# A change to a kernel

A Trainium2 kernel in raw Bass. Each change is traced through the code before it is run; then its result is given, and at the end why.

## The inputs

From the reference program:

~~~python
D_MODEL = 1024
BATCH = 1
SEQ = 256
DEPTH = 2
ATT_HEADS = 4
ATT_HEAD_DIM = 64
ATT_WIDTH = ATT_HEADS * ATT_HEAD_DIM
DILATED_PATTERNS = ((128, 1), (512, 4), (2048, 16))
POOL_WINDOWS = (2, 4, 8, 16)
POOL_GROUP_DIM = 64
POOL_WIDTH = len(POOL_WINDOWS) * POOL_GROUP_DIM
DN_HEADS = 4
DN_HEAD_DIM = 128
DN_WIDTH = DN_HEADS * DN_HEAD_DIM
DN_CONV = 4
DN_CHUNK = 64
MIX_WIDTH = ATT_WIDTH + POOL_WIDTH + DN_WIDTH
IN_SPLITS = (ATT_WIDTH, ATT_WIDTH, ATT_WIDTH, POOL_WIDTH,
             DN_WIDTH, DN_WIDTH, DN_WIDTH, DN_WIDTH, DN_HEADS, DN_HEADS)
IN_WIDTH = sum(IN_SPLITS)
D_FF = 2816
ROPE_THETA = 10000.0
EPS = 1e-6
kernel_name = "hybrid_dilated_pool_deltanet_macaron"
_drawn_inputs = setup_inputs
def setup_inputs(seed: int = 0) -> dict:
    key = jax.random.key(seed)
    ks = jax.random.split(key, 24)
    nrm = lambda kk, shape, fan_in: jax.random.normal(kk, shape, jnp.float32) * (fan_in ** -0.5)
    gain = lambda kk, shape: 1.0 + 0.05 * jax.random.normal(kk, shape, jnp.float32)
    L = DEPTH
    x = jax.random.normal(ks[0], (BATCH, SEQ, D_MODEL), jnp.float32)
    positions = jnp.broadcast_to(jnp.arange(SEQ, dtype=jnp.int32), (BATCH, SEQ))
    dt = jnp.exp(jax.random.uniform(ks[12], (L, DN_HEADS), jnp.float32,
                                    math.log(1e-3), math.log(1e-1)))
    dt_bias = dt + jnp.log(-jnp.expm1(-dt))
    a_log = jnp.log(jax.random.uniform(ks[11], (L, DN_HEADS), jnp.float32, 1.0, 16.0))
    return {
        "x": x,
        "positions": positions,
        "ffn1_norm": gain(ks[1], (L, D_MODEL)),
        "ffn1_w_gate": nrm(ks[2], (L, D_MODEL, D_FF), D_MODEL),
        "ffn1_w_up": nrm(ks[3], (L, D_MODEL, D_FF), D_MODEL),
        "ffn1_w_down": nrm(ks[4], (L, D_FF, D_MODEL), D_FF),
        "mix_norm": gain(ks[5], (L, D_MODEL)),
        "w_in": nrm(ks[6], (L, D_MODEL, IN_WIDTH), D_MODEL),
        "pool_w": nrm(ks[7], (L, len(POOL_WINDOWS), POOL_GROUP_DIM, POOL_GROUP_DIM), POOL_GROUP_DIM),
        "pool_scale": gain(ks[8], (L, POOL_WIDTH)),
        "dn_conv_w": nrm(ks[9], (L, DN_CONV, 3 * DN_WIDTH), DN_CONV),
        "dn_a_log": a_log,
        "dn_dt_bias": dt_bias,
        "dn_out_norm": gain(ks[13], (L, DN_HEAD_DIM)),
        "w_out": nrm(ks[14], (L, MIX_WIDTH, D_MODEL), MIX_WIDTH),
        "ffn2_norm": gain(ks[15], (L, D_MODEL)),
        "ffn2_w_gate": nrm(ks[16], (L, D_MODEL, D_FF), D_MODEL),
        "ffn2_w_up": nrm(ks[17], (L, D_MODEL, D_FF), D_MODEL),
        "ffn2_w_down": nrm(ks[18], (L, D_FF, D_MODEL), D_FF),
        "final_norm": gain(ks[19], (D_MODEL,)),
    }
def setup_inputs(seed=0):
    import zlib
    import numpy as np
    out = dict(_drawn_inputs(seed))
    spreads = {}
    factors = {}
    for name, (base, spread) in spreads.items():
        noise = np.random.default_rng([zlib.crc32(name.encode()), seed]).standard_normal(out[name].shape)
        drawn = base * np.exp(spread * noise) if base else spread * noise
        out[name] = jnp.asarray(drawn.astype(out[name].dtype))
    for name, factor in factors.items():
        out[name] = (out[name] * factor).astype(out[name].dtype)
    return out
~~~

## The kernel

This version passes the check below. Parts that the changes do not touch are left out, as marked.

~~~python
# ... lines 1 to 3 stand in the diff
from concourse import mybir
F32 = mybir.dt.float32
F32R = mybir.dt.float32r
I32 = mybir.dt.int32
ALU = mybir.AluOpType
ACT = mybir.ActivationFunctionType
AX = mybir.AxisListType
P = 128
D_MODEL = 1024
SEQ = 256
DEPTH = 2
D_FF = 2816
EPS = 1e-6
HALVES = SEQ // P
KT = D_MODEL // P
TILES = D_FF // P
NW = 512
ATT_HEADS, ATT_DIM = 4, 64
# ... lines 22 to 25 left out
DN_HEADS = 4
DN_SCALE = 128 ** -0.5
# ... lines 28 to 32 left out
SLOTS = 6
IN_PIECES = ([("qk", h, j) for h in range(DN_HEADS) for j in range(2)] + [("gates", 0, 0)]
             + [("v", h, 0) for h in range(DN_HEADS)] + [("z", h, 0) for h in range(DN_HEADS)])
N_IN_B = len(IN_PIECES)
ATT_PIECES = 2 * ATT_HEADS * ATT_DIM * 2 // P
# ... lines 38 to 44 stand in the diff
FFN_PIECES = 3 * TILES
# ... lines 46 to 51 left out
def tap_row(i):
    return (i % 2) * DN_HEADS + i // 2 if i < 2 * DN_HEADS else i
def mix_occupant(i):
    for q in range(i - 1, -1, -1):
# ... lines 56 to 61 stand in the diff
C_FIRST = C_FREQ + ATT_DIM // 2
# ... lines 63 to 69 left out
C_END = C_POOL + len(POOL_WINDOWS) * (SEQ + P)
R_CONV = 0
R_PSCALE = R_CONV + TAPS * 3 * DN_HEADS
R_ONORM = R_PSCALE + 2
R_END = R_ONORM + 1
# ... lines 75 to 94 left out
        at = C_POOL + g * (SEQ + P)
        c[:, at:at + SEQ] = m[:P]
        c[:, at + SEQ:at + SEQ + P] = m[P:, P:]
    half = ATT_DIM // 2
# ... lines 99 to 102 left out
    def __init__(self, sem, per_layer, start=0):
        self.sem, self.per_layer, self.start = sem, per_layer, start
    def at(self, layer, n):
        return self.sem, layer * self.per_layer + n + self.start
def build(nc, x, positions, ffn1_norm, ffn1_w_gate, ffn1_w_up, ffn1_w_down, mix_norm, w_in, pool_w,
# ... lines 108 to 110 left out
    with ctx:
        def sb(name, shape, dt=F32):
            return ctx.enter_context(nc.sbuf_tensor(name, shape, dt))
        def signal(name, per_layer=0, start=0):
            return Signal(ctx.enter_context(nc.semaphore(name)), per_layer, start)
        cst = sb("cst", [P, C_END])
        xr = sb("xr", [P, HALVES, D_MODEL])
# ... lines 118 to 124 left out
        gact = sb("gact", [P, 2, SEQ])
# ... lines 126 to 132 stand in the diff
        dt_all = sb("dt_all", [P, DEPTH, DN_HEADS])
# ... lines 134 to 152 stand in the diff
        LT = sb("LT", [P, UNITS, P])
# ... lines 154 to 170 left out
        ga = sb("ga", [P, 20, 16])
        O, Vn = grow, LT
# ... lines 173 to 178 stand in the diff
        tbank = [bank[4], bank[5], bank[6], bank[7]]
        ident = cst[:, C_IDENT:C_IDENT + P]
# ... lines 181 to 184 left out
        consts_in = signal("consts_in")
        x_in = [signal(f"x_in{c}") for c in range(HALVES)]
        masks_in = signal("masks_in")
        rows_in = signal("rows_in")
# ... lines 189 to 197 stand in the diff
        hi_cast = signal("hi_cast", LAYER_PIECES)
# ... lines 199 to 210 stand in the diff
        gates_done = signal("gates_done", 2 * TILES, 2)
        ups_done = signal("ups_done", 2 * TILES, 2)
        downs_done = signal("downs_done", 2 * TILES, 2)
        silu_done = signal("silu_done", 2 * TILES, 2)
        mul_done = signal("mul_done", 2 * TILES, 2)
        ah_done = signal("ah_done", 2 * TILES, 2)
        al_done = signal("al_done", 2 * TILES, 2)
        acc_half = signal("acc_half", 3)
# ... lines 219 to 226 left out
        sumsq = signal("sumsq", 4)
        ln2 = signal("ln2", 4)
        inv_done = signal("inv_done", 4)
        normed = signal("normed", 4)
# ... lines 231 to 305 left out
        def cols(ap, layer, first, width=P):
# ... lines 307 to 311 left out
        def _(sp):
            for c in range(HALVES):
# ... lines 314 to 320 stand in the diff
                sp.dma_start(dst, src).then_inc(landed[s].sem, 16)
            def load_tile(layer, f, t, par):
# ... lines 323 to 370 left out
            sp.wait_ge(out_ready.sem, 1)
            sp.dma_start(out[0, 0:P, :], big[:, 0, :]).then_inc(out_written.sem, 16)
            sp.wait_ge(out_ready.sem, 2)
            sp.dma_start(out[0, P:SEQ, :], big[:, 1, :]).then_inc(out_written.sem, 16)
            sp.wait_ge(out_written.sem, 32)
# ... lines 376 to 382 stand in the diff
                    u = LT[:, 4 * c:4 * c + 4, :]
# ... lines 384 to 386 left out
                for c in range(HALVES):
# ... lines 388 to 398 left out
                    h = ATT_DIM // 2
                    nc.gpsimd.tensor_tensor(o8[:, :, 0:h], o8[:, :, 0:h], t8[:, :, h:],
# ... lines 401 to 406 stand in the diff
                pe.sem_inc(s.sem, n)
            pe.wait_ge(consts_in.sem, 16)
            pe.wait_ge(rows_in.sem, 16 * 3)
            for l in range(DEPTH):
                nc.tensor.transpose(bank[0][:, l * P:l * P + R_END], prm_rows[:, l, :],
                                    cst[0:R_END, C_IDENT:C_IDENT + R_END]).then_inc(prm_turned.sem, 1)
            def three(outp, lh, ll, rh, rl, start, stop):
                nc.tensor.matmul(outp, lh, rh, start=start, stop=False)
                nc.tensor.matmul(outp, lh, rl, start=False, stop=False)
# ... lines 416 to 426 stand in the diff
                    m = three(outp, piece(Wh, s)[:, k, :], piece(Wl, s)[:, k, :], Xh[:, k, :], Xl[:, k, :],
                              k == 0, k == KT - 1)
                return m
            def gate_up(layer, f, t, par):
                T = t + f * TILES
                pe.wait_ge(*lo_cast.at(layer, t * 3 + (FFN_BASE[f] + 1)))
                pe.wait_ge(*silu_done.at(layer, T - 1))
                column_piece(gbank[par][:, 0:SEQ], 3 * par).then_inc(gates_done.sem, 1)
# ... lines 435 to 449 left out
            def ffn(layer, f):
                pe.wait_ge(*xl_done.at(layer, 8 * f + 4))
                gate_up(layer, f, 0, 0)
                gate_up(layer, f, 1, 1)
                down(layer, f, 0, 0, first=True)
                with pe.Fori(0, TILES // 2 - 1) as g:
                    gate_up(layer, f, g * 2 + 2, 0)
                    down(layer, f, g * 2 + 1, 1)
                    gate_up(layer, f, g * 2 + 3, 1)
                    down(layer, f, g * 2 + 2, 0)
                down(layer, f, TILES - 1, 1, last=True)
            def mixer(layer):
# ... lines 462 to 467 stand in the diff
# ... lines 468 to 735 left out
        def landed_use(layer, f, t_use, s):
            before = 0 if f == 0 else SLOT_USES_FFN + SLOT_USES_MIX[s]
            return landed[s].sem, layer * landed[s].per_layer + (t_use * 16) + 16 * (before + 1)
# ... lines 739 to 745 stand in the diff
                return proj, q + 1 if q < 8 else q
# ... lines 747 to 752 stand in the diff
                return nc.scalar.activation(Wh[:, s, :], raw[:, s, :], ACT.Copy).then_inc(hi_cast.sem, 1)
            def hi_mix(layer, i):
                s = MIX_SLOTS[i]
                act.wait_ge(landed[s].sem, layer * landed[s].per_layer
                            + 16 * (SLOT_USES_FFN + MIX_SLOTS[:i].count(s) + 1))
# ... lines 758 to 782 stand in the diff
                        act.wait_ge(*turned.at(layer, 4 * n + 2 * c + b + 1))
# ... lines 784 to 790 stand in the diff
                    if next_use is not None:
# ... lines 792 to 797 stand in the diff
                cast(0, gates_done)
                cast(1, ups_done)
                act.wait_ge(*mul_done.at(layer, T + 1))
# ... lines 801 to 812 stand in the diff
                def conv_dst(i):
                    return QK[:, i // 2, i % 2, :] if i < 8 else VT[:, i - 8, :]
                def conv_first(i):
                    col = R_CONV + 3 * 3 * DN_HEADS + tap_row(i)
                    act.wait_ge(*proj.at(layer, i + 1))
                    nc.scalar.activation(conv_dst(i), pieces[i][:, 0:SEQ], ACT.Copy,
                                         scale=prm[:, col:col + 1]).then_inc(conv1.sem, 1)
# ... lines 820 to 822 left out
                def square(h):
                    act.wait_ge(*conv_act.at(layer, 2 * h + 2))
                    if h >= 3:
# ... lines 826 to 840 stand in the diff
# ... lines 841 to 850 left out
                conv_first(8)
# ... lines 852 to 868 stand in the diff
                for c in range(HALVES):
# ... lines 870 to 875 stand in the diff
# ... lines 876 to 878 left out
                hi_mix(layer, 17)
# ... lines 880 to 885 stand in the diff
# ... lines 886 to 976 left out
# ... lines 977 to 983 stand in the diff
                          pool_scale.rearrange("l (r c) -> r l c", c=P)).then_inc(rows_in.sem, 16)
            act.dma_start(prm_rows[R_ONORM:R_END, :, :],
                          dn_out_norm.rearrange("(a l) c -> a l c", a=1)).then_inc(rows_in.sem, 16)
            act.dma_start(dt_all[:, :, :].rearrange("p l h -> p (l h)"),
                          dn_dt_bias.rearrange("l h -> (l h)").partition_broadcast(P)).then_inc(small_in.sem, 16)
            act.dma_start(al_all[:, :, :].rearrange("p l h -> p (l h)"),
                          dn_a_log.rearrange("l h -> (l h)").partition_broadcast(P)).then_inc(small_in.sem, 16)
            for l in range(DEPTH):
                for a in range(2):
# ... lines 993 to 1017 stand in the diff
            def lo(s):
                return nc.vector.tensor_tensor(Wl[:, s, :], raw[:, s, :], Wh[:, s, :].bitcast(F32),
                                               ALU.subtract).then_inc(lo_cast.sem, 1)
            def lo_piece(layer, index, s):
                dve.wait_ge(*hi_cast.at(layer, index + 1))
# ... lines 1023 to 1047 stand in the diff
                        dve.wait_ge(*xh_done.at(layer, 4 * n + 2 * c + b + 1))
                        t = slice(c * P, (c + 1) * P)
# ... lines 1050 to 1062 stand in the diff
                nc.vector.tensor_tensor(hid[:, par, :], ubank[par][:, 0:SEQ], gact[:, par, :],
                                        ALU.mult).then_inc(mul_done.sem, 1)
                cast(1)
                dve.wait_ge(*ah_done.at(layer, T + 1))
# ... lines 1067 to 1088 stand in the diff
                    dst = QK[:, i // 2, i % 2, :] if i < 8 else VT[:, i - 8, :]
# ... lines 1090 to 1100 left out
                def small(op):
                    count[0] += 1
                    op.then_inc(gstep.sem, 1)
                    dve.wait_ge(*gstep.at(layer, count[0]))
# ... lines 1105 to 1107 left out
                def row(n):
                    return ga[:, n, 0:8].rearrange("p (c e) -> p c e", c=2)
                def per_head(n):
                    return ga[:, n, 0:4].unsqueeze(1).broadcast_to([P, 2, 4])
# ... lines 1112 to 1131 left out
                small(nc.vector.tensor_tensor(row(13), row(12), e, ALU.mult))
                dve.wait_ge(*gln.at(layer, 1))
# ... lines 1134 to 1140 stand in the diff
                                        ALU.mult).then_inc(tri_g.sem, 1)
                conv_rest(9)
# ... lines 1143 to 1150 stand in the diff
                conv_rest(10)
# ... lines 1152 to 1290 left out
                for c in range(HALVES):
                    dve.wait_ge(*y_hi.at(layer, c + 1))
                    nc.vector.tensor_tensor(Xl[:, 4:8, c * P:(c + 1) * P], Yf[:, 4 * c:4 * c + 4, :],
# ... lines 1294 to 1372 stand in the diff
def kernel(**inputs):
    import concourse.bacc as bacc
# ... lines 1375 to 1384 left out
~~~

## The check

Each version is built for the chip and then run in the instruction-level simulator with its race detector on. The run must end, and the outputs must be finite and agree with the reference within bounds. A version can fail by a data race, a semaphore race, a deadlock, NaN or inf, wrong values, a read of memory that it has not written, or a refusal by the build. The simulator fills memory that was never written with NaN and refuses most reads of bytes that still belong to an earlier tile.

## Change 1, to the kernel above

~~~diff
--- before.py
+++ after.py
@@ -1,3 +1,4 @@
+import math
 from contextlib import ExitStack
 import numpy as np
 import concourse.bass as bass
@@ -38,7 +39,8 @@
 ATT_GROUPS = [(0, 3), (3, 3), (6, 2)]
 OUT_PIECES = KT
 MIX_SLOTS = ([i % SLOTS for i in range(N_IN_B)] + [i % SLOTS for i in range(ATT_PIECES)]
-             + [(4 + i) % SLOTS for i in range(OUT_PIECES)])
+             + [2, 3, 4, 5, 0, 1, 3, 4])
+assert len(MIX_SLOTS) == N_IN_B + ATT_PIECES + OUT_PIECES
 FIRST_ATT = N_IN_B
 FIRST_OUT = N_IN_B + ATT_PIECES
 MIX_PIECES = len(MIX_SLOTS)
@@ -56,6 +58,7 @@
         if MIX_SLOTS[q] == MIX_SLOTS[i]:
             return q
     return -1
+LN_EXP, SILU = "natural_log_exp_and_others", "silu_and_others"
 LEVELS = (2, 4, 8, 16, 32, 64)
 C_IDENT = 0
 C_FREQ = C_IDENT + P
@@ -126,7 +129,7 @@
         hid = sb("hid", [P, 2, SEQ])
         norm_w = sb("norm_w", [P, D_MODEL])
         stat = sb("stat", [P, HALVES, 8])
-        bias = sb("bias", [P, 2])
+        bias = sb("bias", [P, 1])
         prm_rows = sb("prm_rows", [R_END, DEPTH, P])
         prm_all = sb("prm_all", [P, DEPTH, R_END])
         prm = sb("prm", [P, R_END])
@@ -134,19 +137,22 @@
         al_all = sb("al_all", [P, DEPTH, DN_HEADS])
         pos_i = sb("pos_i", [P, HALVES], I32)
         pos_f = sb("pos_f", [P, HALVES])
-        cosd = sb("cosd", [P, HALVES, ATT_DIM])
-        sind = sb("sind", [P, HALVES, ATT_DIM])
+        trig = sb("trig", [P, 2, HALVES, ATT_DIM])
+        sind, cosd = trig[:, 0, :, :], trig[:, 1, :, :]
+        diag = sb("diag", [P, HALVES, P])
         QK = sb("QK", [P, DN_HEADS, 2, SEQ])
         VT = sb("VT", [P, DN_HEADS, SEQ])
         SZ = sb("SZ", [P, DN_HEADS, SEQ])
         early = sb("early", [P, 10 * 256])
         sq = early[:, 0:1536].rearrange("p (b t) -> p b t", b=3)
         inv = early[:, 1536:2560].rearrange("p (b t) -> p b t", b=2)
+        def inv_of(h):
+            return inv[:, h, :] if h < 2 else sq[:, h - 1, :]
         V = early[:, 0:1024].rearrange("p (u d) -> p u d", u=UNITS)
         Kn = early[:, 1024:1536].rearrange("p (h d) -> p h d", h=DN_HEADS)
         Vd = early[:, 1536:2048].rearrange("p (h d) -> p h d", h=DN_HEADS)
         St = early[:, 2048:2560].rearrange("p (h d) -> p h d", h=DN_HEADS)
-        ang = early[:, 0:768].rearrange("p (n t) -> p n t", n=6)
+        ang = early[:, 0:6 * SEQ].rearrange("p (n t) -> p n t", n=6)
         big = sb("big", [P, HALVES, D_MODEL])
         dec = sb("dec", [P, UNITS, P])
         grow = sb("grow", [P, UNITS, P])
@@ -173,6 +179,7 @@
         Dsq = qkr[:, 0, :]
         R1, QS = Dm[:, 0:4, :], Dm[:, 4:8, :]
         Yf = PM
+        squares = hid[:, :, :].rearrange("p a t -> p (a t)")
         bank = [ctx.enter_context(nc.psum_tensor(f"bank{i}", [P, NW], F32)) for i in range(8)]
         acc = [[bank[0], bank[1]], [bank[2], bank[3]]]
         gbank, ubank = [bank[4], bank[6]], [bank[5], bank[7]]
@@ -189,9 +196,8 @@
         small_in = signal("small_in")
         zeroed = signal("zeroed")
         prm_turned = signal("prm_turned")
-        prologue = signal("prologue")
-        pro_step = signal("pro_step")
-        trig = signal("trig")
+        pos_in = signal("pos_in")
+        trig_step = signal("trig_step")
         out_ready = signal("out_ready")
         out_written = signal("out_written")
         landed = [signal(f"landed{s}", 16 * SLOT_USES[s]) for s in range(SLOTS)]
@@ -199,12 +205,15 @@
         lo_cast = signal("lo_cast", LAYER_PIECES, SLOTS)
         out_used = signal("out_used", OUT_PIECES)
         norm_w_in = signal("norm_w_in", 16 * 3)
-        x_new = signal("x_new", 12, 0)
-        ss_done = signal("ss_done", 6)
+        x_new = signal("x_new", 12)
+        ss_done = signal("ss_done", 12)
+        var_done = signal("var_done", 6)
         ln_done = signal("ln_done", 6)
         rs_done = signal("rs_done", 6)
-        newton = signal("newton", 24)
-        rows_normed = signal("rows_normed", 6, 2)
+        newton = signal("newton", 12)
+        diag_done = signal("diag_done", 6)
+        xw_pool = signal("xw_pool", 9, 3)
+        xw_dve = signal("xw_dve", 3, 1)
         turned = signal("turned", 12)
         xh_done = signal("xh_done", 12)
         xl_done = signal("xl_done", 12)
@@ -314,7 +323,8 @@
                 sp.dma_start(xr[:, c, :], x[0, c * P:(c + 1) * P, :]).then_inc(x_in[c].sem, 16)
             sp.dma_start(cst[:, 0:C_FIRST], consts[:, 0:C_FIRST]).then_inc(consts_in.sem, 16)
             def load_norm(layer, n, src):
-                sp.wait_ge(*rows_normed.at(layer, 2 * n))
+                sp.wait_ge(*xw_pool.at(layer, 3 * n))
+                sp.wait_ge(*xw_dve.at(layer, n))
                 sp.dma_start(norm_w[:, :], src.partition_broadcast(P)).then_inc(norm_w_in.sem, 16)
             def load(layer, index, s, src, dst):
                 sp.wait_ge(*lo_cast.at(layer, index - SLOTS + 1))
@@ -376,7 +386,61 @@
         @block.gpsimd
         def _(pool):
             one = pool.to_reg(1.0)
+            pool.sem_inc(xw_pool.sem, 3)
+            n_step = [0]
+            def step(op):
+                n_step[0] += 1
+                op.then_inc(trig_step.sem, 1)
+                pool.wait_ge(trig_step.sem, n_step[0])
+            both = ang[:, 0, :]
+            turns, tmp, square, poly = ang[:, 1, :], ang[:, 2, :], ang[:, 3, :], ang[:, 4, :]
+            pool.wait_ge(pos_in.sem, 16)
+            pool.wait_ge(consts_in.sem, 16)
+            step(nc.gpsimd.tensor_copy(pos_f[:, :], pos_i[:, :]))
+            half = ATT_DIM // 2
+            freq = cst[:, C_FREQ:C_FREQ + half].unsqueeze(1).broadcast_to([P, 2, half])
+            for i in range(2):
+                for c in range(HALVES):
+                    th = both[:, (2 * i + c) * ATT_DIM:(2 * i + c + 1) * ATT_DIM].rearrange("p (a e) -> p a e", a=2)
+                    step(nc.gpsimd.tensor_scalar(th, freq, pos_f[:, c:c + 1], None, ALU.mult))
+            TURN = 2 * np.pi
+            parts = [6.28125, 0.0, 0.0]
+            parts[1] = float(np.round((TURN - parts[0]) * 2 ** 20) / 2 ** 20)
+            parts[2] = TURN - parts[0] - parts[1]
+            rounder = 1.5 * 2 ** 23
+            for i, quarter in enumerate((0.0, 0.25)):
+                h = slice(i * SEQ // 2, (i + 1) * SEQ // 2)
+                step(nc.gpsimd.tensor_scalar(turns[:, h], both[:, h], 1.0 / TURN, quarter, ALU.mult, ALU.add))
+            step(nc.gpsimd.tensor_scalar(turns, turns, rounder, None, ALU.add))
+            step(nc.gpsimd.tensor_scalar(turns, turns, -rounder, None, ALU.add))
+            for part in parts:
+                step(nc.gpsimd.tensor_scalar(tmp, turns, -part, None, ALU.mult))
+                step(nc.gpsimd.tensor_tensor(both, both, tmp, ALU.add))
+            step(nc.gpsimd.tensor_scalar(both[:, SEQ // 2:], both[:, SEQ // 2:], TURN / 4, None, ALU.add))
+            pi_parts = (float(np.float32(np.pi)), float(np.pi - np.float32(np.pi)))
+            for sign, pick in ((1.0, ALU.min), (-1.0, ALU.max)):
+                step(nc.gpsimd.tensor_scalar(tmp, both, -1.0, sign * pi_parts[0], ALU.mult, ALU.add))
+                step(nc.gpsimd.tensor_scalar(tmp, tmp, sign * pi_parts[1], None, ALU.add))
+                step(nc.gpsimd.tensor_tensor(both, both, tmp, pick))
+            step(nc.gpsimd.tensor_tensor(square, both, both, ALU.mult))
+            series = [(-1.0) ** k / math.factorial(2 * k + 1) for k in range(8)]
+            step(nc.gpsimd.tensor_scalar(poly, square, series[7], series[6], ALU.mult, ALU.add))
+            for k in range(5, 0, -1):
+                step(nc.gpsimd.tensor_tensor(poly, poly, square, ALU.mult))
+                step(nc.gpsimd.tensor_scalar(poly, poly, series[k], None, ALU.add))
+            step(nc.gpsimd.tensor_tensor(poly, poly, square, ALU.mult))
+            step(nc.gpsimd.tensor_tensor(poly, poly, both, ALU.mult))
+            step(nc.gpsimd.tensor_tensor(trig[:, :, :, :].rearrange("p i c e -> p (i c e)"), both, poly, ALU.add))
+            def weigh_rows(layer, n):
+                for i in range(3):
+                    c, b = divmod(i, 2)
+                    q = slice(b * NW, (b + 1) * NW)
+                    pool.wait_ge(*norm_w_in.at(layer, 16 * (n + 1)))
+                    pool.wait_ge(*x_new.at(layer, 4 * n + i + 1))
+                    nc.gpsimd.tensor_tensor(big[:, c, q], xr[:, c, q], norm_w[:, q], ALU.mult).then_inc(xw_pool.sem, 1)
             with pool.Fori(0, DEPTH) as layer:
+                weigh_rows(layer, 0)
+                weigh_rows(layer, 1)
                 for c in range(HALVES):
                     pool.wait_ge(*lt_raw.at(layer, 2 * c + 2))
                     pool.sem_inc(lt_seen.sem, 1)
@@ -401,6 +465,8 @@
                                             ALU.subtract).then_inc(roped.sem, 1)
                     nc.gpsimd.tensor_tensor(o8[:, :, h:], o8[:, :, h:], t8[:, :, 0:h],
                                             ALU.add).then_inc(roped.sem, 1)
+                weigh_rows(layer, 2)
+            weigh_rows(DEPTH, 0)
         @block.tensor
         def _(pe):
             for s, n in ((gates_done, 2), (ups_done, 2), (downs_done, 2)):
@@ -416,11 +482,16 @@
                 return nc.tensor.matmul(outp, ll, rh, start=False, stop=stop)
             def turn_rows(layer, n):
                 for c in range(HALVES):
-                    pe.wait_ge(*rows_normed.at(layer, 2 * n + c + 1))
+                    pe.wait_ge(*diag_done.at(layer, 2 * n + c + 1))
                     for b in range(2):
+                        if c == 1 and b == 1:
+                            pe.wait_ge(*xw_dve.at(layer, n + 1))
+                        else:
+                            pe.wait_ge(*xw_pool.at(layer, 3 * n + 2 * c + b + 1))
                         for k in range(4):
-                            m = nc.tensor.transpose(tbank[2 * c + b][:, k * P:(k + 1) * P],
-                                                    big[:, c, (4 * b + k) * P:(4 * b + k + 1) * P], ident)
+                            m = nc.tensor.matmul(tbank[2 * c + b][:, k * P:(k + 1) * P],
+                                                 big[:, c, (4 * b + k) * P:(4 * b + k + 1) * P], diag[:, c, :],
+                                                 start=True, stop=True)
                         m.then_inc(turned.sem, 1)
             def column_piece(outp, s):
                 for k in range(KT):
@@ -462,6 +533,7 @@
                 def split(i):
                     pe.wait_ge(*lo_cast.at(layer, MIX_BASE + i + 1))
                 pe.wait_ge(*xl_done.at(layer, 8))
+                pe.wait_ge(masks_in.sem, 16)
                 for i in range(8):
                     split(i)
                     column_piece(bank[i][:, 0:SEQ], MIX_SLOTS[i]).then_inc(proj.sem, 1)
@@ -739,7 +811,8 @@
         def mix_free(i):
             q = mix_occupant(i)
             if q < 0:
-                return downs_done, TILES - 1 + (MIX_SLOTS[i] >= 3)
+                tile, part = divmod(MIX_SLOTS[i], 3)
+                return (gates_done, ups_done, downs_done)[part], TILES - 1 + tile
             if q == 8:
                 return gates_in, 1
             if q < FIRST_ATT:
@@ -747,6 +820,8 @@
             if q < FIRST_OUT:
                 return att_in, 2 * [g for g, (a, n) in enumerate(ATT_GROUPS) if a <= q - FIRST_ATT][-1] + 2
             return out_used, q - FIRST_OUT + 1
+        def last_out_use(layer, s):
+            return out_used.at(layer, max(k for k in range(OUT_PIECES) if MIX_SLOTS[FIRST_OUT + k] == s) + 1)
         @block.scalar
         def _(act):
             def hi(s):
@@ -758,25 +833,28 @@
                 sig, n = mix_free(i)
                 act.wait_ge(*sig.at(layer, n))
                 hi(s)
-            def hi_first(layer, f):
-                for s in range(3):
-                    act.wait_ge(*landed_use(layer, f, 0, s))
-                    if f == 0:
-                        act.wait_ge(*downs_done.at(layer, -1))
-                    else:
-                        act.wait_ge(*out_used.at(layer, 3 + s))
-                    hi(s)
+            def hi_first(layer, f, s):
+                act.wait_ge(*landed_use(layer, f, 0, s))
+                if f == 0:
+                    act.wait_ge(*downs_done.at(layer, -1))
+                else:
+                    act.wait_ge(*last_out_use(layer, s))
+                hi(s)
             def norm(layer, n):
-                for c in range(HALVES):
-                    act.wait_ge(*x_new.at(layer, 4 * n + 2 * c + 2))
-                    nc.scalar.activation(big[:, c, :], xr[:, c, :], ACT.Square,
-                                         accum_out=stat[:, c, 0:1]).then_inc(ss_done.sem, 1)
-                    act.wait_ge(*ss_done.at(layer, 2 * n + c + 1))
-                    nc.scalar.activation(stat[:, c, 1:2], stat[:, c, 0:1], ACT.Ln, bias=bias[:, 0:1],
-                                         scale=1.0 / D_MODEL).then_inc(ln_done.sem, 1)
-                    act.wait_ge(*ln_done.at(layer, 2 * n + c + 1))
-                    nc.scalar.activation(stat[:, c, 2:3], stat[:, c, 1:2], ACT.Exp,
-                                         scale=-0.5).then_inc(rs_done.sem, 1)
+                act.preload_act_table_set(LN_EXP)
+                for c in range(HALVES):
+                    for b in range(2):
+                        act.wait_ge(*x_new.at(layer, 4 * n + 2 * c + b + 1))
+                        nc.scalar.activation(squares, xr[:, c, b * NW:(b + 1) * NW], ACT.Square, scale=D_MODEL ** -0.5,
+                                             accum_out=stat[:, c, b:b + 1]).then_inc(ss_done.sem, 1)
+                    if c == 1:
+                        inverse(layer, n, 0)
+                inverse(layer, n, 1)
+            def inverse(layer, n, c):
+                act.wait_ge(*var_done.at(layer, 2 * n + c + 1))
+                nc.scalar.activation(stat[:, c, 3:4], stat[:, c, 2:3], ACT.Ln).then_inc(ln_done.sem, 1)
+                act.wait_ge(*ln_done.at(layer, 2 * n + c + 1))
+                nc.scalar.activation(stat[:, c, 4:5], stat[:, c, 3:4], ACT.Exp, scale=-0.5).then_inc(rs_done.sem, 1)
             def split_rows(layer, n):
                 for c in range(HALVES):
                     for b in range(2):
@@ -784,7 +862,7 @@
                         nc.scalar.activation(Xh[:, 4 * b:4 * b + 4, c * P:(c + 1) * P],
                                              tbank[2 * c + b][:, :].rearrange("p (k t) -> p k t", k=4),
                                              ACT.Copy).then_inc(xh_done.sem, 1)
-            def step(layer, f, t, par, next_use):
+            def step(layer, f, t, par, next_use, follow=None):
                 T = t + f * TILES
                 s = 3 * (1 - par)
                 def cast(j, used):
@@ -792,6 +870,8 @@
                         act.wait_ge(*landed_use(layer, f, next_use, s + j))
                         act.wait_ge(*used.at(layer, T))
                         hi(s + j)
+                    elif follow is not None:
+                        follow(j)
                 act.wait_ge(*gates_done.at(layer, T + 1))
                 act.wait_ge(*mul_done.at(layer, T - 1))
                 nc.scalar.activation(gact[:, par, :], gbank[par][:, 0:SEQ], ACT.Silu).then_inc(silu_done.sem, 1)
@@ -801,12 +881,12 @@
                 act.wait_ge(*downs_done.at(layer, T - 1))
                 nc.scalar.activation(aH[:, par, :], hid[:, par, :], ACT.Copy).then_inc(ah_done.sem, 1)
                 cast(2, downs_done)
-            def ffn(layer, f):
+            def ffn(layer, f, follow):
                 with act.Fori(0, TILES // 2 - 1) as g:
                     step(layer, f, g * 2, 0, g)
                     step(layer, f, g * 2 + 1, 1, g + 1)
                 step(layer, f, TILES - 2, 0, TILES // 2 - 1)
-                step(layer, f, TILES - 1, 1, None)
+                step(layer, f, TILES - 1, 1, None, follow)
             def mixer(layer):
                 act.wait_ge(*prm_set.at(layer, 1))
                 pieces = ([bank[i] for i in range(8)] + [bank[1], bank[2], bank[7], bank[0]])
@@ -826,15 +906,13 @@
                         act.wait_ge(*sumsq.at(layer, h - 2))
                     nc.scalar.activation(sq[:, h % 3, :], QK[:, h, :, :].rearrange("p a t -> p (a t)"),
                                          ACT.Square).then_inc(squared.sem, 1)
+                def log_norm(h):
+                    act.wait_ge(*sumsq.at(layer, h + 1))
+                    nc.scalar.activation(inv_of(h), bank[3 + h][:, :], ACT.Ln,
+                                         bias=bias[:, 0:1]).then_inc(ln2.sem, 1)
                 def inverse_norm(h):
-                    act.wait_ge(*sumsq.at(layer, h + 1))
-                    if h >= 2:
-                        act.wait_ge(*normed.at(layer, h - 1))
-                    nc.scalar.activation(inv[:, h % 2, :], bank[3 + h][:, :], ACT.Ln,
-                                         bias=bias[:, 0:1]).then_inc(ln2.sem, 1)
                     act.wait_ge(*ln2.at(layer, h + 1))
-                    nc.scalar.activation(inv[:, h % 2, :], inv[:, h % 2, :], ACT.Exp,
-                                         scale=-0.5).then_inc(inv_done.sem, 1)
+                    nc.scalar.activation(inv_of(h), inv_of(h), ACT.Exp, scale=-0.5).then_inc(inv_done.sem, 1)
                 def z_silu(h):
                     act.wait_ge(*proj.at(layer, 13 + h))
                     nc.scalar.activation(SZ[:, h, :], bank[(4, 5, 2, 3)[h]][:, 0:SEQ],
@@ -852,17 +930,21 @@
                 hi_mix(layer, 12)
                 conv_first(9)
                 square(3)
+                act.preload_act_table_set(LN_EXP)
                 act.wait_ge(*gstep.at(layer, 4))
+                nc.scalar.activation(ga[:, 19, 0:4], ga[:, 15, 0:4], ACT.Exp)
                 nc.scalar.activation(ga[:, 3, :], ga[:, 2, :], ACT.Exp).then_inc(gexp.sem, 1)
                 act.wait_ge(*gstep.at(layer, 5))
                 nc.scalar.activation(ga[:, 5, 0:8], ga[:, 4, 0:8], ACT.Ln).then_inc(gln.sem, 1)
-                inverse_norm(0)
-                hi_mix(layer, 13)
-                inverse_norm(1)
-                conv_first(10)
-                inverse_norm(2)
-                hi_mix(layer, 14)
-                inverse_norm(3)
+                for h in range(DN_HEADS):
+                    log_norm(h)
+                    inverse_norm(h)
+                    if h == 0:
+                        hi_mix(layer, 13)
+                    if h == 1:
+                        conv_first(10)
+                    if h == 2:
+                        hi_mix(layer, 14)
                 conv_first(11)
                 act.wait_ge(*cum_read.at(layer, 1))
                 nc.scalar.activation(ga[:, 17, 0:8], ga[:, 16, 0:8], ACT.Exp).then_inc(eg_done.sem, 1)
@@ -870,6 +952,7 @@
                     act.wait_ge(*diff_done.at(layer, c + 1))
                     nc.scalar.activation(dec[:, 4 * c:4 * c + 4, :], dec[:, 4 * c:4 * c + 4, :],
                                          ACT.Exp).then_inc(decayed.sem, 1)
+                act.preload_act_table_set(SILU)
                 hi_mix(layer, 15)
                 hi_mix(layer, 16)
                 z_silu(0)
@@ -880,6 +963,7 @@
                 hi_mix(layer, 18)
                 z_silu(2)
                 z_silu(3)
+                act.preload_act_table_set(LN_EXP)
                 for c in range(HALVES):
                     act.wait_ge(*v_turned.at(layer, c + 1))
                     act.wait_ge(*normed.at(layer, 4))
@@ -977,7 +1061,7 @@
                 hi_mix(layer, 31)
                 hi_mix(layer, 32)
             act.dma_start(pos_i[:, :], positions[0].rearrange("(c p) -> p c", p=P),
-                          allow_slow_non_contiguous=True).then_inc(small_in.sem, 16)
+                          allow_slow_non_contiguous=True).then_inc(pos_in.sem, 16)
             act.dma_start(prm_rows[0:R_PSCALE, :, :],
                           dn_conv_w.rearrange("l t (r c) -> (t r) l c", c=P)).then_inc(rows_in.sem, 16)
             act.dma_start(prm_rows[R_PSCALE:R_ONORM, :, :],
@@ -993,25 +1077,24 @@
                     act.dma_start(pw[a * POOL_DIM:(a + 1) * POOL_DIM, l, :, :],
                                   pool_w[l].rearrange("(j a) c d -> a c j d", a=2)[a]).then_inc(small_in.sem, 16)
             act.dma_start(cst[:, C_FIRST:], consts[:, C_FIRST:]).then_inc(masks_in.sem, 16)
-            act.wait_ge(*trig.at(0, 1))
-            nc.scalar.activation(sind[:, :, :].rearrange("p c e -> p (c e)"), ang[:, 3, :], ACT.Sin).then_inc(prologue.sem, 1)
-            nc.scalar.activation(cosd[:, :, :].rearrange("p c e -> p (c e)"), ang[:, 5, :], ACT.Sin).then_inc(prologue.sem, 1)
-            act.wait_ge(small_in.sem, 16 * (2 * DEPTH + 3))
-            nc.scalar.activation(al_all[:, :, :], al_all[:, :, :], ACT.Exp).then_inc(prologue.sem, 1)
             with act.Fori(0, DEPTH) as layer:
-                hi_first(layer, 0)
+                hi_first(layer, 0, 0)
                 norm(layer, 0)
+                act.preload_act_table_set(SILU)
                 split_rows(layer, 0)
-                ffn(layer, 0)
-                for i in range(3):
-                    hi_mix(layer, i)
+                hi_first(layer, 0, 1)
+                hi_first(layer, 0, 2)
+                ffn(layer, 0, lambda j: hi_mix(layer, j))
                 norm(layer, 1)
+                act.preload_act_table_set(SILU)
                 split_rows(layer, 1)
                 mixer(layer)
-                hi_first(layer, 1)
+                for s in range(3):
+                    hi_first(layer, 1, s)
                 norm(layer, 2)
+                act.preload_act_table_set(SILU)
                 split_rows(layer, 2)
-                ffn(layer, 1)
+                ffn(layer, 1, None)
             norm(DEPTH, 0)
         @block.vector
         def _(dve):
@@ -1023,25 +1106,33 @@
                 lo(s)
             def lo_mix(layer, i):
                 lo_piece(layer, MIX_BASE + i, MIX_SLOTS[i])
-            def inverse_rms(layer, n, c, weight_loads):
-                m = 4 * (2 * n + c)
+            def variance(layer, n, c):
                 st = [stat[:, c, i:i + 1] for i in range(8)]
-                dve.wait_ge(*ss_done.at(layer, 2 * n + c + 1))
-                nc.vector.tensor_scalar(st[3], st[0], 1.0 / D_MODEL, EPS, ALU.mult, ALU.add).then_inc(newton.sem, 1)
-                dve.wait_ge(*newton.at(layer, m + 1))
+                dve.wait_ge(*ss_done.at(layer, 4 * n + 2 * c + 2))
+                nc.vector.tensor_scalar(st[2], st[0], st[1], EPS, ALU.add, ALU.add).then_inc(var_done.sem, 1)
+            def refine(layer, n, c):
+                st = [stat[:, c, i:i + 1] for i in range(8)]
                 dve.wait_ge(*rs_done.at(layer, 2 * n + c + 1))
-                nc.vector.scalar_tensor_tensor(st[4], st[3], st[2], st[2], ALU.mult, ALU.mult).then_inc(newton.sem, 1)
-                dve.wait_ge(*newton.at(layer, m + 2))
-                nc.vector.tensor_scalar(st[5], st[4], -0.5, 1.5, ALU.mult, ALU.add).then_inc(newton.sem, 1)
-                dve.wait_ge(*newton.at(layer, m + 3))
-                nc.vector.tensor_tensor(st[6], st[5], st[2], ALU.mult).then_inc(newton.sem, 1)
-                dve.wait_ge(*newton.at(layer, m + 4))
+                nc.vector.scalar_tensor_tensor(st[5], st[2], st[4], st[4], ALU.mult, ALU.mult).then_inc(newton.sem, 1)
+                dve.wait_ge(*newton.at(layer, 2 * (2 * n + c) + 1))
+                nc.vector.tensor_scalar(st[6], st[5], -0.5, 1.5, ALU.mult, ALU.add).then_inc(newton.sem, 1)
+                dve.wait_ge(*newton.at(layer, 2 * (2 * n + c) + 2))
+                return st[6], st[4]
+            def weigh_quarter(layer, n):
                 dve.wait_ge(*norm_w_in.at(layer, 16 * (n + 1)))
-                return nc.vector.scalar_tensor_tensor(big[:, c, :], xr[:, c, :], st[6], norm_w[:, :],
-                                                      ALU.mult, ALU.mult)
-            def norm(layer, n):
-                for c in range(HALVES):
-                    inverse_rms(layer, n, c, None).then_inc(rows_normed.sem, 1)
+                nc.vector.tensor_tensor(big[:, 1, NW:], xr[:, 1, NW:], norm_w[:, NW:], ALU.mult).then_inc(xw_dve.sem, 1)
+            def norm(layer, n, update_quarter):
+                update_quarter(0, 0)
+                update_quarter(0, 1)
+                update_quarter(1, 0)
+                variance(layer, n, 0)
+                update_quarter(1, 1)
+                for c in range(HALVES):
+                    a, b = refine(layer, n, c)
+                    nc.vector.tensor_scalar(diag[:, c, :], ident, a, b, ALU.mult, ALU.mult).then_inc(diag_done.sem, 1)
+                    if c == 0:
+                        variance(layer, n, 1)
+                        weigh_quarter(layer, n)
             def split_rows(layer, n):
                 for c in range(HALVES):
                     for b in range(2):
@@ -1050,13 +1141,15 @@
                         nc.vector.tensor_tensor(Xl[:, 4 * b:4 * b + 4, t],
                                                 tbank[2 * c + b][:, :].rearrange("p (k t) -> p k t", k=4),
                                                 Xh[:, 4 * b:4 * b + 4, t].bitcast(F32), ALU.subtract).then_inc(xl_done.sem, 1)
-            def step(layer, f, t, par, cast_next):
+            def step(layer, f, t, par, cast_next, follow=None):
                 T = t + f * TILES
                 s = 3 * (1 - par)
                 def cast(j):
                     if cast_next:
                         dve.wait_ge(*hi_cast.at(layer, t * 3 + (FFN_BASE[f] + 3 + j + 1)))
                         lo(s + j)
+                    elif follow is not None:
+                        follow(j)
                 cast(0)
                 dve.wait_ge(*silu_done.at(layer, T + 1))
                 dve.wait_ge(*ups_done.at(layer, T + 1))
@@ -1067,22 +1160,22 @@
                 nc.vector.tensor_tensor(aL[:, par, :], hid[:, par, :], aH[:, par, :].bitcast(F32),
                                         ALU.subtract).then_inc(al_done.sem, 1)
                 cast(2)
-            def ffn(layer, f):
+            def ffn(layer, f, follow):
                 with dve.Fori(0, TILES // 2 - 1) as g:
                     step(layer, f, g * 2, 0, True)
                     step(layer, f, g * 2 + 1, 1, True)
                 step(layer, f, TILES - 2, 0, True)
-                step(layer, f, TILES - 1, 1, False)
+                step(layer, f, TILES - 1, 1, False, follow)
             def update(layer, part, scale, done):
-                for c in range(HALVES):
-                    if c == 0:
-                        dve.wait_ge(*acc_half.at(layer, part + 1))
-                    else:
-                        dve.wait_ge(*done)
-                    for n in range(2):
-                        r = xr[:, c, n * NW:(n + 1) * NW]
-                        nc.vector.scalar_tensor_tensor(r, acc[c][n][:, :], scale, r, ALU.mult,
-                                                       ALU.add).then_inc(x_new.sem, 1)
+                def quarter(c, b):
+                    if b == 0:
+                        if c == 0:
+                            dve.wait_ge(*acc_half.at(layer, part + 1))
+                        else:
+                            dve.wait_ge(*done)
+                    r = xr[:, c, b * NW:(b + 1) * NW]
+                    nc.vector.scalar_tensor_tensor(r, acc[c][b][:, :], scale, r, ALU.mult, ALU.add).then_inc(x_new.sem, 1)
+                return quarter
             def mixer(layer):
                 def conv_rest(i):
                     src = ([bank[b] for b in range(8)] + [bank[1], bank[2], bank[7], bank[0]])[i]
@@ -1134,7 +1227,7 @@
                 small(nc.vector.tensor_tensor(ga[:, 11, 0:8], ga[:, 11, 0:8], ga[:, 5, 0:8], ALU.mult))
                 small(nc.vector.tensor_tensor(ga[:, 11, 0:8], ga[:, 11, 0:8], ga[:, 13, 0:8], ALU.max))
                 small(nc.vector.scalar_tensor_tensor(ga[:, 1, 0:8], ga[:, 1, 0:8], 0.0, ga[:, 11, 0:8], ALU.max, ALU.add))
-                small(nc.vector.tensor_tensor(row(9), row(1), per_head(15), ALU.mult))
+                small(nc.vector.scalar_tensor_tensor(row(9), row(1), -1.0, per_head(19), ALU.mult, ALU.mult))
                 beta, gc, eg, neg_e = ga[:, 7, :], ga[:, 16, :], ga[:, 17, :], ga[:, 18, :]
                 nc.vector.tensor_tensor(grow[:, :, :], tri.unsqueeze(1).broadcast_to([P, UNITS, P]),
                                         ga[:, 9, 0:8].unsqueeze(2).broadcast_to([P, UNITS, P]),
@@ -1143,8 +1236,8 @@
                 def l2norm(h):
                     dve.wait_ge(*inv_done.at(layer, h + 1))
                     q, k = QK[:, h, 0, :], QK[:, h, 1, :]
-                    nc.vector.scalar_tensor_tensor(q, q, DN_SCALE, inv[:, h % 2, 0:SEQ], ALU.mult, ALU.mult)
-                    nc.vector.tensor_tensor(k, k, inv[:, h % 2, SEQ:], ALU.mult).then_inc(normed.sem, 1)
+                    nc.vector.scalar_tensor_tensor(q, q, DN_SCALE, inv_of(h)[:, 0:SEQ], ALU.mult, ALU.mult)
+                    nc.vector.tensor_tensor(k, k, inv_of(h)[:, SEQ:], ALU.mult).then_inc(normed.sem, 1)
                 l2norm(0)
                 lo_mix(layer, 13)
                 l2norm(1)
@@ -1294,79 +1387,55 @@
                                             Xh[:, 4:8, c * P:(c + 1) * P].bitcast(F32), ALU.subtract).then_inc(y_lo.sem, 1)
                 lo_mix(layer, 31)
                 lo_mix(layer, 32)
-            for s, n in ((lo_cast, SLOTS), (silu_done, 2), (mul_done, 2), (ah_done, 2), (al_done, 2), (rows_normed, 2)):
+            for s, n in ((lo_cast, SLOTS), (silu_done, 2), (mul_done, 2), (ah_done, 2), (al_done, 2), (xw_dve, 1)):
                 dve.sem_inc(s.sem, n)
             nc.vector.memset(bias[:, 0:1], EPS).then_inc(zeroed.sem, 1)
-            nc.vector.memset(bias[:, 1:2], 1.0).then_inc(zeroed.sem, 1)
-            dve.wait_ge(small_in.sem, 16 * (2 * DEPTH + 3))
+            dve.wait_ge(zeroed.sem, 1)
             dve.wait_ge(consts_in.sem, 16)
-            n_pro = [0]
-            def pro(op):
-                n_pro[0] += 1
-                op.then_inc(pro_step.sem, 1)
-                dve.wait_ge(pro_step.sem, n_pro[0])
-            pro(nc.vector.tensor_copy(pos_f[:, :], pos_i[:, :]))
-            half = ATT_DIM // 2
-            freq = cst[:, C_FREQ:C_FREQ + half].unsqueeze(1).broadcast_to([P, 2, half])
-            for c in range(HALVES):
-                th = ang[:, 0, c * ATT_DIM:(c + 1) * ATT_DIM].rearrange("p (a e) -> p a e", a=2)
-                pro(nc.vector.tensor_scalar(th, freq, pos_f[:, c:c + 1], None, ALU.mult))
-            TURN = 2 * np.pi
-            parts = [6.28125, 0.0, 0.0]
-            parts[1] = float(np.round((TURN - parts[0]) * 2 ** 20) / 2 ** 20)
-            parts[2] = TURN - parts[0] - parts[1]
-            rounder = 1.5 * 2 ** 23
-            for quarter, at in ((0.0, 3), (0.25, 5)):
-                pro(nc.vector.tensor_scalar(ang[:, 1, :], ang[:, 0, :], 1.0 / TURN, quarter, ALU.mult, ALU.add))
-                pro(nc.vector.tensor_scalar(ang[:, 1, :], ang[:, 1, :], rounder, None, ALU.add))
-                pro(nc.vector.tensor_scalar(ang[:, 1, :], ang[:, 1, :], -rounder, None, ALU.add))
-                pro(nc.vector.scalar_tensor_tensor(ang[:, 2, :], ang[:, 1, :], -parts[0], ang[:, 0, :], ALU.mult, ALU.add))
-                pro(nc.vector.scalar_tensor_tensor(ang[:, 2, :], ang[:, 1, :], -parts[1], ang[:, 2, :], ALU.mult, ALU.add))
-                pro(nc.vector.scalar_tensor_tensor(ang[:, 2, :], ang[:, 1, :], -parts[2], ang[:, 2, :], ALU.mult, ALU.add))
-                pro(nc.vector.tensor_scalar(ang[:, at - 1, :] if at == 5 else ang[:, 2, :], ang[:, 2, :],
-                                            quarter * TURN, None, ALU.add))
-                pro(nc.vector.tensor_scalar(ang[:, at, :], ang[:, at - 1, :] if at == 5 else ang[:, 2, :],
-                                            3.1415925, -3.1415925, ALU.min, ALU.max))
-            pro(nc.vector.tensor_copy(pos_f[:, 0:1], ang[:, 5, 0:1]))
-            nc.vector.tensor_copy(pos_f[:, 1:2], ang[:, 3, 0:1]).then_inc(trig.sem, 1)
             dve.wait_ge(prm_turned.sem, DEPTH)
-            pro(nc.vector.tensor_copy(prm_all[:, :, :], bank[0][:, 0:DEPTH * P]
-                                      .rearrange("p (l r) -> p l r", l=DEPTH)[:, :, 0:R_END]))
-            dve.wait_ge(prologue.sem, 3)
-            pro(nc.vector.tensor_scalar(al_all[:, :, :], al_all[:, :, :], -1.0, None, ALU.mult))
+            nc.vector.tensor_copy(prm_all[:, :, :], bank[0][:, 0:DEPTH * P]
+                                  .rearrange("p (l r) -> p l r", l=DEPTH)[:, :, 0:R_END]).then_inc(zeroed.sem, 1)
             dve.wait_ge(zeroed.sem, 2)
-            dve.wait_ge(masks_in.sem, 16)
             for c in range(HALVES):
                 dve.wait_ge(x_in[c].sem, 16)
                 dve.sem_inc(x_new.sem, 2)
+            def no_update(c, b):
+                pass
             with dve.Fori(0, DEPTH) as layer:
+                norm(layer, 0, no_update)
+                split_rows(layer, 0)
+                for s in range(3):
+                    lo_piece(layer, s, s)
+                ffn(layer, 0, lambda j: lo_mix(layer, j) if j < 2 else None)
+                norm(layer, 1, update(layer, 0, 0.5, downs_done.at(layer, TILES)))
+                split_rows(layer, 1)
+                lo_mix(layer, 2)
+                dve.wait_ge(small_in.sem, 16 * (2 * DEPTH + 2))
+                dve.wait_ge(masks_in.sem, 16)
                 nc.vector.tensor_copy(prm[:, :], prm_all[:, bass.ds(layer, 1), :].squeeze(1))
                 nc.vector.tensor_copy(pwl[:, :, :].rearrange("p j d -> p (j d)"),
                                       pw[:, bass.ds(layer, 1), :, :].squeeze(1).rearrange("p j d -> p (j d)"))
                 nc.vector.tensor_copy(ga[:, 14, 0:4], dt_all[:, bass.ds(layer, 1), :].squeeze(1))
                 nc.vector.tensor_copy(ga[:, 15, 0:4], al_all[:, bass.ds(layer, 1), :].squeeze(1)).then_inc(prm_set.sem, 1)
                 dve.wait_ge(*prm_set.at(layer, 1))
-                lo_piece(layer, 0, 0)
-                norm(layer, 0)
-                lo_piece(layer, 1, 1)
-                split_rows(layer, 0)
-                lo_piece(layer, 2, 2)
-                ffn(layer, 0)
-                for i in range(3):
-                    lo_mix(layer, i)
-                update(layer, 0, 0.5, downs_done.at(layer, TILES))
-                norm(layer, 1)
-                split_rows(layer, 1)
                 mixer(layer)
                 for j in range(3):
                     lo_piece(layer, FFN_BASE[1] + j, j)
-                update(layer, 1, 1.0, out_used.at(layer, OUT_PIECES))
-                norm(layer, 2)
+                norm(layer, 2, update(layer, 1, 1.0, out_used.at(layer, OUT_PIECES)))
                 split_rows(layer, 2)
-                ffn(layer, 1)
-                update(layer, 2, 0.5, downs_done.at(layer, 2 * TILES))
+                ffn(layer, 1, None)
+                quarter = update(layer, 2, 0.5, downs_done.at(layer, 2 * TILES))
+                for c in range(HALVES):
+                    for b in range(2):
+                        quarter(c, b)
+            variance(DEPTH, 0, 0)
+            variance(DEPTH, 0, 1)
+            weigh_quarter(DEPTH, 0)
+            dve.wait_ge(*xw_dve.at(DEPTH, 1))
             for c in range(HALVES):
-                inverse_rms(DEPTH, 0, c, None).then_inc(out_ready.sem, 1)
+                a, b = refine(DEPTH, 0, c)
+                dve.wait_ge(*xw_pool.at(DEPTH, 2 + c))
+                nc.vector.tensor_scalar(big[:, c, :], big[:, c, :], a, b, ALU.mult, ALU.mult).then_inc(out_ready.sem, 1)
 _INS = ("x", "positions", "ffn1_norm", "ffn1_w_gate", "ffn1_w_up", "ffn1_w_down", "mix_norm", "w_in", "pool_w",
         "pool_scale", "dn_conv_w", "dn_a_log", "dn_dt_bias", "dn_out_norm", "w_out", "ffn2_norm", "ffn2_w_gate",
         "ffn2_w_up", "ffn2_w_down", "final_norm")
~~~

### Trace

1. The diff in order.
- `math` is imported. Out pieces take slots `[2,3,4,5,0,1,3,4]`. Table-set names are added.
- `bias` shrinks to one column. `trig` replaces separate `sind`/`cosd`. `diag` and `inv_of` are new, `ang` widens to 1536 columns, and `squares` aliases `hid`.
- Semaphores `pos_in`, `trig_step`, `var_done`, `diag_done`, `xw_pool`, `xw_dve` appear; `rows_normed` and the prologue ones go.
- SP: `load_norm` waits on `xw_pool` and `xw_dve`.
- Pool: computes the sine table and weighs three quarters of `big`.
- PE: multiplies `big` by `diag` into banks 4 to 7, and waits for `masks_in`.
- ACT: `mix_free`, `last_out_use`, split `hi_first`, new `norm`, `follow`, four-buffer `inv_of`, `ga[:,19]`, table preloads.
- DVE: `variance`, `refine`, `weigh_quarter`, quarter updates, later `prm` copies, new tail.

2. Sine table: is it right? `both` holds four 64-column angle blocks, matching `trig` as (i, c, e). The second half rounds theta/TURN + 0.25, subtracts the turns, then adds TURN/4, so it lies in [-pi, pi]. `min(both, pi - both)` and `max(both, -pi - both)` fold to ±pi/2. The loop k = 5..1 followed by `*square`, `*both`, `+both` is the odd series. Each Pool instruction is followed by its `trig_step` wait. `pos_i` is covered by `pos_in`, and `C_FREQ` by `consts_in`. The values hold.

3. Counts of the new semaphores. `xw_pool` starts at 3 and gains 9 per layer. PE waits for 3n+1, 3n+2 and 3n+3 for three quarters and `xw_dve` n+1 for the last. At layer 0, n=0, `load_norm` needs 3 and 1, given by the two `sem_inc`. For n=1 it needs 6 and 2, which are all readers of the previous `norm_w`. `x_new` is 4 initially and gains 12 per layer, so DEPTH asks for up to 28 and the total is 28. These counts agree.

4. Does the norm handshake cycle? DVE updates three quarters, then `variance(0)` waits for `ss_done` 4n+2, which needs only the first two. The fourth update follows, ACT squares it and runs `inverse(0)` on `var_done` 2n+1. DVE refines, writes `diag[:,0]`, and computes `variance(1)` from `ss_done` 4n+4. ACT's `inverse(1)` follows. No cycle. Newton waits cover the same-engine scalar hazards that the VectorE page warns of; `st[2]` reaches `refine` through `var_done`, ACT and `rs_done`.

5. Is the normalised transpose correct? Square uses scale 1024^-0.5, so the two accumulators sum to the mean square. `diag` is identity times both factors of the refined inverse. `lhsT.T @ rhs` with `big` stationary gives feature by token, each token scaled. Four standalone start/stop groups use disjoint columns; clearing bits leaves finished data. `squares` overwrites `hid` only after `x_new`, which follows the FFN's downs and hence their `al_done` inputs. This place is sound.

6. `inv_of(2)` is sq[1] and `inv_of(3)` is sq[2]. Their old readers are sums 1 and 2; `log_norm` waits for `sumsq` 3 and 4. The V copy still waits for `normed` 4. The writer of Kn is left out.

7. Gates: `ga[:,19,0:4]` is written on ACT just before the `gexp` instruction, and DVE waits for the later `gln`. The product with -1 restores the old sign. `small_in` drops by exactly one DMA, matching 2*DEPTH+2. Any omitted use of `bias[:,1:2]` cannot be checked. The Trainium skill does not say whether `silu_and_others` exists.

8. Early mixer casts: slots 0, 1, 2 wait for gate, up and down count 21, which is tile 20's use. Slots 3 to 5 wait for 22. In the last step ACT casts 0 and 1 before waiting for `mul_done`, so DVE's casts do not block it. The earlier `Wh`/`Wl` overwrite is safe.

9. New slot order. N_IN_B = 17, ATT_PIECES = 8, FIRST_OUT = 25. Out pieces 25..32 sit in 2,3,4,5,0,1,3,4. Compute side: pieces 31 and 32 follow 26 and 27, and `mix_free` gives `out_used` 2 and 3. `last_out_use` gives 5, 6 and 2 for slots 0, 1, 2. Wh and Wl are protected on ACT.

10. Does the raw buffer have the same protection? SP's loader is `sp.wait_ge(*lo_cast.at(layer, index - SLOTS + 1))`, and the next line is the DMA into the slot. Count index-5 proves only that pieces up to index-6 were subtracted. In the old order, FFN2's first six pieces had predecessors exactly six back: mixer pieces 27..32 in slots 0..5.

11. With the new order: FFN_BASE[1] = 66+33 = 99, and piece 99 goes to slot 0. Its predecessor is mixer piece 29, layer index 95, whose `lo` brings the count to 96. With its own index the loader waits for 94. Piece 100, slot 1: predecessor 96, needed 97, waited 95. Piece 102, slot 3: predecessor 97, needed 98, waited 97. Piece 103, slot 4: predecessor 98, needed 99, waited 98. Pieces 101 and 104 are safe.

12. Could another printed wait close it? `load_norm(layer, 2)` waits for n=1 weighings, long past. ACT's `last_out_use` delays the cast, not the DMA. SP may issue piece 99 after `lo` of piece 93, while ACT's `hi_mix(29)` or DVE's `lo_mix(29)` has yet to read `raw[:,0,:]`. The two DMAs also share `landed[0]`.

13. A qualification: the old mixer already had distance 4 (piece 25 in slot 4 after 21), so the omitted mixer calls cannot simply pass the piece number. SP's code for these loads is left out as well; an occupant-aware index there would close the gap. The old FFN2 order needed none, and nothing in the diff touches it.

14. Weighing: norm, sine table, gates and early casts close. The one place without a closing line is the SP prefetch of FFN2's first tiles over raw slots 0, 1, 3 and 4. The forecast is a data race between that DMA and the mixer's last casts, with a semaphore race on `landed` as a lesser form. The unseen code for these loads keeps a pass possible.

Verdict before the run: it fails with a data race (chance of passing: 41 in 100).

### Result

The version was refused by the build.

~~~text
AssertionError: tensor_tensor on nc.gpsimd: min with in0 dt.float32, in1 dt.float32 and out dt.float32 has no Pool-engine datapath: with a floating-point out the Pool engine runs only pow, or add, subtract and mult on floating-point inputs (neuron-cc: NCC_IBIR766 "the Pool engine only supports pow/add/subtract/mult for float TensorTensor", or NCC_IXCG966 / NCC_IXCG083 when in0 is a 32- or 64-bit integer); use nc.vector.tensor_tensor
  line 1451, in kernel: build(nc, **args)
  line 386, in build: @block.gpsimd
  line 424, in _: step(nc.gpsimd.tensor_tensor(both, both, tmp, pick))
~~~

## Trying a fix

The message refuses a float32 `min` through `nc.gpsimd.tensor_tensor`; with a floating-point out it lists only pow, add, subtract and mult. Its line 424 is `step(nc.gpsimd.tensor_tensor(both, both, tmp, pick))`, added by change 1; `pick` is `ALU.min` on the first pass and `ALU.max` on the second, equally outside the list. Both passes fold the angle from [-pi, pi] to ±pi/2 for an eight-term sine series. A repair must give the sine without a two-tensor minimum or maximum. Dropping the fold and taking ten terms does this on Pool with add and mult alone: the first dropped term at pi is pi^21/21!, about 5e-10. Moving the fold to VectorE would need handshakes both ways. The other printed Pool tensor_tensor calls use mult, add or subtract.

~~~diff
--- before.py
+++ after.py
@@ -418,13 +418,8 @@
                 step(nc.gpsimd.tensor_tensor(both, both, tmp, ALU.add))
             step(nc.gpsimd.tensor_scalar(both[:, SEQ // 2:], both[:, SEQ // 2:], TURN / 4, None, ALU.add))
-            pi_parts = (float(np.float32(np.pi)), float(np.pi - np.float32(np.pi)))
-            for sign, pick in ((1.0, ALU.min), (-1.0, ALU.max)):
-                step(nc.gpsimd.tensor_scalar(tmp, both, -1.0, sign * pi_parts[0], ALU.mult, ALU.add))
-                step(nc.gpsimd.tensor_scalar(tmp, tmp, sign * pi_parts[1], None, ALU.add))
-                step(nc.gpsimd.tensor_tensor(both, both, tmp, pick))
             step(nc.gpsimd.tensor_tensor(square, both, both, ALU.mult))
-            series = [(-1.0) ** k / math.factorial(2 * k + 1) for k in range(8)]
-            step(nc.gpsimd.tensor_scalar(poly, square, series[7], series[6], ALU.mult, ALU.add))
-            for k in range(5, 0, -1):
+            series = [(-1.0) ** k / math.factorial(2 * k + 1) for k in range(10)]
+            step(nc.gpsimd.tensor_scalar(poly, square, series[9], series[8], ALU.mult, ALU.add))
+            for k in range(7, 0, -1):
                 step(nc.gpsimd.tensor_tensor(poly, poly, square, ALU.mult))
                 step(nc.gpsimd.tensor_scalar(poly, poly, series[k], None, ALU.add))
~~~

No Pool tensor_tensor with min or max remains, so this refusal ends. `step` counts itself, so `trig_step` stays consistent, and no buffer is added. Near ±pi the larger terms cancel, leaving a rounding error of roughly 1e-6 at worst, likely within bounds. The refusal came before simulation, so the raw-slot race of steps 9 to 13 could still appear if the left-out code for these loads uses the plain index; that is the main risk. Chance of passing: 62 in 100.

The patched version failed with a data race.

~~~text
RaceCondition: Single-core race (core 0)
WRITE(hid) without proper synchronization with prior op WRITE(hid) which is Activation instruction #13, but this WRITE is only synchronized with Activation instructions through #0.
Prior Instruction I-2834 : ACT Activation wait:S[x_new]>=R[Activation_tmp_2831] out=[dt.float32@hid_set:[[512, 128], [1, 512]], dt.float32@stat_set:[[16, 128], [1, 1]]] in=[dt.float32@xr_set:[[2048, 128], [1, 512]], 0, 0.03125, 0] func=ActivationFunctionType.Square  update:S[ss_done]++1
Current Instruction I-2838 : ACT Activation wait:S[x_new]>=R[Activation_tmp_2835] out=[dt.float32@hid_set:[[512, 128], [1, 512]], dt.float32@stat_set+1:[[16, 128], [1, 1]]] in=[dt.float32@xr_set+512:[[2048, 128], [1, 512]], 0, 0.03125, 0] func=ActivationFunctionType.Square  update:S[ss_done]++1
  F
~~~

### A second try, on top of the first

The run shows the first fault gone: the version builds, and another fault that the refusal hid now shows. The message names two Square activations writing `hid`: the prior, I-2834 (#13), reads `xr` from column 0 and accumulates into `stat` column 0; the current, I-2838, reads from column 512 into column 1. These are b = 0 and b = 1 of change 1's `norm`, which writes every result to `squares`, an alias of all of `hid`. The current one waits only for `x_new`, so it is synchronized with Activation only through #0. The pairs across c = 0 and c = 1, and b = 0 and b = 1 of the second half, have the same slip. Each later Square needs its predecessor's `ss_done` increment; across norms, `var_done` already carries it.

~~~diff
--- before.py
+++ after.py
@@ -841,4 +841,6 @@
                     for b in range(2):
                         act.wait_ge(*x_new.at(layer, 4 * n + 2 * c + b + 1))
+                        if c or b:
+                            act.wait_ge(*ss_done.at(layer, 4 * n + 2 * c + b))
                         nc.scalar.activation(squares, xr[:, c, b * NW:(b + 1) * NW], ACT.Square, scale=D_MODEL ** -0.5,
                                              accum_out=stat[:, c, b:b + 1]).then_inc(ss_done.sem, 1)
~~~

Before Square number 2c + b + 1 of a norm, exactly 4n + 2c + b increments of `ss_done` exist, twelve a layer, so each wait names its predecessor and cannot deadlock. The waits also order later increments after those that `variance` counts. No buffer or new semaphore is added. What remains is what this early race hid: the slot reuse by FFN2's first loads, whose code is left out, and the sine's rounding. The first weighs most. Chance of passing: 56 in 100.

The patched version passed the check.

The run confirms that the build accepts the ten-term sine and that the patched version passes; it was not run on a chip. Both faults are cured, with no more order than the shared `squares` needs. The patch gives up the fold to ±pi/2, so larger terms cancel near ±pi, and any overlap of one Square with the next. Separate outputs for the Squares were another possible cure. The first try said that a repair must do without a two-tensor minimum or maximum; that holds only on Pool, for the message itself names `nc.vector.tensor_tensor`. In the printed code nothing reads `hid` after a Square before VectorE's product writes it anew, so the order of these writes does not change the outputs; the added waits give the order that the race detector asks for. The forecast race did not appear.

## Why change 1 failed

The first rule comes from the message: with a floating-point output, Pool `tensor_tensor` runs only pow, or add, subtract and mult on floating-point inputs. Before the change the clamp to ±3.1415925 ran on `nc.vector` as a `tensor_scalar`, so this clamp asked Pool for no minimum or maximum.

The second fault has its own rule, which the race report applies: two writes of the same bytes need an order even when ScalarE issues both, and neither result is read. The old `norm` wrote a different half, `big[:, c, :]`, in each pass, and waited on `ss_done` and `ln_done` before it went on. The change put all four Squares of a norm on `squares` and left the wait on those sums to VectorE's `variance`, which orders none of the next three Squares after the one before it.

On a chip. The build refuses this version, so no program exists and nothing reaches a chip.

The trace in hindsight. Step 2 checked the mathematics and the waits of the fold and concluded "The values hold". It did not ask whether Pool could run those operations. The move from `nc.vector` to `nc.gpsimd` made engine, operation and dtype a new combination.

Step 5's "This place is sound" was also too quick. It ordered the first Square after the FFN's use of `hid`, but did not compare the Squares with each other. The second run reported the first such pair of writes. Step 14 repeated both errors when it said that the norm and the sine table close and that the SP prefetch was the one place without a closing line.

Step 9 misread `last_out_use`: slot 2 appears only at position 0 of the out pieces, so its value is 1, not 2.

The race forecast in steps 10 to 14 concerns slot order and SP waits that neither patch touches, and the passing run reported no race there. Step 13 had named what could close it, an occupant-aware index in the left-out code; whether it does so is not shown.

To carry over. When arithmetic moves from `nc.vector` to `nc.gpsimd`, check each `tensor_tensor` by operation and dtype before its values. When several ACT or DVE instructions share an output that nothing reads, such as `squares`, still look for a wait, a chain of waits through other engines, or an explicit drain, between each write and the next.
